# A change to a kernel

A Trainium2 kernel in raw Bass. Each change is traced through the code before it is run; then its result is given, and at the end why.

## The inputs

From the reference program:

~~~python
D_MODEL = 1024
BATCH = 1
SEQ = 256
DEPTH = 2
DEC_BATCH = 8
DEC_SEQ = 4
PAST_LEN = 2048
PAGE_SIZE = 128
N_MIXERS = 2
N_MLSTM_LAYERS = (DEPTH + 1) // 2
N_NSA_LAYERS = DEPTH // 2
NORM_EPS = 1e-6
M_HEADS = 8
M_DK = D_MODEL // 16
M_DV = D_MODEL // M_HEADS
M_CHUNK = 64
M_PROJ = 2 * M_HEADS * M_DK + 2 * M_HEADS * M_DV + 2 * M_HEADS
A_HEADS = 16
A_KV = 4
A_REP = A_HEADS // A_KV
A_DH = D_MODEL // A_HEADS
ROT_DIM = A_DH // 4
ROPE_THETA = 500000.0
CMP_STRIDE = 16
CMP_LEN = 2 * CMP_STRIDE
CMP_HID = A_DH
SEL_BLK = 64
N_SEL = 16
WINDOW = 512
SEL_QBLK = 64
WIN_QBLK = 128
A_QW = A_HEADS * A_DH
A_KVW = 3 * 2 * A_KV * A_DH
A_PROJ = A_QW + A_KVW + 3 * A_HEADS
ATTN_SCALE = A_DH ** -0.5
P_HEADS = 8
P_NKEYS = 128
P_EXPERTS = P_NKEYS * P_NKEYS
P_QDIM = 256
P_TOPK = 16
P_TOK_BLK = 256
kernel_name = 'hybrid_mlstm_nsa_peer_step'
~~~

## The kernel

This version passes the check below. Parts that the changes do not touch are left out, as marked.

~~~python
from contextlib import ExitStack
import numpy as np
import concourse.bass as bass
from concourse import mybir
F32 = mybir.dt.float32
I32 = mybir.dt.int32
U32 = mybir.dt.uint32
ALU = mybir.AluOpType
ACT = mybir.ActivationFunctionType
AX = mybir.AxisListType
P = 128
D = 1024
DC = D // P
# ... lines 14 to 17 left out
TILES = [(0, 128), (128, 128), (256, NDEC)]
NT = len(TILES)
# ... lines 20 to 32 left out
def constants():
# ... lines 34 to 42 left out
    put("ident", np.eye(P))
# ... lines 44 to 48 left out
    put("last", (i == P - 1)[:, None] * np.ones((1, P)))
# ... lines 50 to 75 left out
    put("stack32", [[float(p % NDEC == t) for t in range(NDEC)] for p in range(P)])
    head = ("tri", "tri_dec", "mask", "mask_dec", "sel_head", "last", "last_dec", "last_state", "seq_q", "seq_k",
# ... lines 78 to 85 left out
HEAD = ("tri", "tri_dec", "mask", "mask_dec", "sel_head", "last", "last_dec", "last_state", "seq_q", "seq_k",
# ... lines 87 to 124 left out
def norm_stage(nc, name, M, gain_b, gain_in, h):
    with Stage(nc, name) as st:
# ... lines 127 to 134 left out
        groups = [(t, g) for t in range(NT) for g in range(DC // 4)]
        with nc.Block() as block:
            @block.vector
            def _(dve):
                step = Chain(dve, vec)
                for t, (_, n) in enumerate(TILES):
# ... lines 141 to 145 left out
                for t, (_, n) in enumerate(TILES):
# ... lines 147 to 152 left out
            def _(pe):
                for k, (t, g) in enumerate(groups):
# ... lines 155 to 158 left out
                    for c in range(4):
                        mm = pe.transpose(tr[k % 4][:, c, 0:n], h[0:n, t, (4 * g + c) * P:(4 * g + c + 1) * P],
                                          M.ident[0:n, 0:n])
                    mm.then_inc(turned, 1)
            @block.scalar
            def _(act):
                for t, (_, n) in enumerate(TILES):
                    act.wait_ge(mean_ready, t + 1)
                    act.activation(ss[0:n, t:t + 1], ss[0:n, NT + t:NT + t + 1], ACT.Sqrt).then_inc(root_ready, 1)
                for k, (t, g) in enumerate(groups):
# ... lines 169 to 174 left out
def project_stage(nc, name, M, weight, jobs, gain, loads, keep, banks, beside):
    w_view = weight.rearrange("(c p) n -> p c n", p=P)
    with Stage(nc, name) as st:
# ... lines 178 to 181 left out
        def load(sp, j):
            col, n, _, _ = jobs[j]
            sp.dma_start(w[:, j % WRING, :, 0:n], w_view[:, :, col:col + n]).then_inc(w_in[j % WRING], 16)
# ... lines 185 to 195 left out
        for j, (col, n, kind, dst) in enumerate(jobs):
# ... lines 197 to 199 left out
        with nc.Block() as block:
# ... lines 201 to 209 left out
            def _(pe):
                for q, (j, k) in enumerate(outs):
# ... lines 212 to 229 left out
            def _(act):
                for q, (j, k) in enumerate(outs):
                    _, n, kind, dst = jobs[j]
                    place, func, scale = dst(k)
# ... lines 234 to 239 left out
                    act.activation(place, src, func, scale=scale).then_inc(stored, 1)
                    beside.act(act, q)
class GateChain:
# ... lines 243 to 248 left out
    def __init__(self, st, M, gates, bias, k_T, m_nat, m_T, loads_done):
        self.M, self.gates, self.bias, self.k_T, self.m_nat, self.m_T = M, gates, bias, k_T, m_nat, m_T
# ... lines 251 to 270 left out
        (self.vec, self.sca, self.az_ready, self.l_ready, self.mm, self.cp, self.arg_ready, self.w_ready, self.kn_mm,
         self.kn_cp, self.prep, self.biased, self.spread_out) = (st.sem(n) for n in (
             "g_vec", "g_sca", "az_ready", "l_ready", "gate_mm", "gate_cp", "arg_ready", "w_ready", "kn_mm", "kn_cp",
             "prep", "biased", "spread_out"))
        self.tri = [M.c("tri"), M.c("tri"), M.c("tri_dec")]
        self.last = [M.c("last"), M.c("last"), M.c("last_dec")]
    def turn(self, pe, t):
# ... lines 278 to 280 left out
        for c in range(4):
            mm = pe.transpose(self.ps[0:n, c * P:(c + 1) * P], self.k_T[:, c, t0:t0 + n], self.M.ident[:, :])
        mm.then_inc(self.kn_mm, 1)
    def product(self, pe, t, k):
        n, ps, ident = TILES[t][1], self.ps, self.M.ident
# ... lines 286 to 290 left out
        elif k == 1:
            mm = pe.transpose(ps[0:MH, 0:n], self.g[0:n, t, :], ident[0:n, 0:n])
        elif k == 2:
            mm = pe.transpose(ps[0:n, 0:MH], self.top_T[:, t, 0:n], ident[0:MH, 0:MH])
        elif k == 3:
            mm = pe.matmul(ps[0:n, 0:MH], self.last[t][0:n, 0:n], self.top[0:n, t, :], start=True, stop=True)
        elif k == 4:
            mm = pe.transpose(ps[0:MH, 0:n], self.m_all[0:n, t, :], ident[0:n, 0:n])
        elif k == 5:
            mm = pe.matmul(ps[0:n, 0:MH], self.last[t][0:n, 0:n], self.m_all[0:n, t, :], start=True, stop=True)
        else:
            pe.wait_ge(self.w_ready, t + 1)
            if t < 2:
                mm = pe.matmul(ps[:, 0:MH], self.M.c("last"), self.w_all[:, 0, t, :], start=True, stop=True)
# ... lines 305 to 316 left out
    def weights(self, act, t):
        n = TILES[t][1]
        act.wait_ge(self.arg_ready, t + 1)
        act.activation(self.w_all[0:n, :, t, :], self.arg[0:n, :, t, :], ACT.Exp).then_inc(self.w_ready, 1)
    def act(self, act, q):
        if q == self.TURN_AT:
            act.wait_ge(self.az_ready, 1)
            act.activation(self.z[:, 2], self.z[:, 1], ACT.Exp, scale=-1.0).then_inc(self.sca, 1)
# ... lines 325 to 328 left out
    def answer(self, dve, step, t, k):
# ... lines 330 to 336 left out
        elif k == 2:
# ... lines 338 to 348 left out
            if t:
                self.spread(dve, t)
# ... lines 351 to 363 left out
        elif k == 7:
# ... lines 365 to 368 left out
            dve.wait_ge(self.w_ready, t + 1)
# ... lines 370 to 373 left out
    def spread(self, dve, t):
        n = TILES[t][1]
        if t == 2:
            dve.wait_ge(self.biased, 2)
        dve.tensor_tensor(self.by_head[:, t % 2, :, 0:n], self.ntop_T[:, t, None, 0:n].to_broadcast([MH, MH, n]),
                          self.M.ident[0:MH, 0:MH, None].to_broadcast([MH, MH, n]), ALU.mult).then_inc(self.spread_out, 1)
    def dve(self, dve, stored):
# ... lines 381 to 395 left out
        for t, (t0, n) in enumerate(TILES):
# ... lines 397 to 404 left out
def mlstm_stage(nc, M, I, O, hid, w_out, w_out_in):
    with Stage(nc, "mx") as outer:
# ... lines 407 to 458 left out
        with Stage(nc, "mr") as st:
# ... lines 460 to 482 left out
            pooled, spread, gained, kws_ready = (st.sem(n) for n in ("pooled", "spread", "gained", "kws_ready"))
            cm = {n: M.c(n) for n in ("tri", "tri_dec", "mask", "mask_dec", "sel_head", "last", "last_dec",
# ... lines 485 to 487 left out
            with nc.Block() as block:
                @block.tensor
                def _(pe):
                    pe.wait_ge(loads_done, 16 * LOADS)
                    def biases(t, half):
# ... lines 493 to 500 left out
                        pe.matmul(out, M.ident[0:n, 0:n], mask[t][0:n, None, 0:n].to_broadcast([n, 4, n]), start=False,
                                  stop=True).then_inc(biased, 1)
                    biases(0, 0)
                    for t, (t0, n) in enumerate(TILES):
# ... lines 505 to 512 left out
                        if t == 2:
                            pe.wait_ge(spread, 1)
# ... lines 515 to 551 left out
                    pe.transpose(ps_a[0:5 * MH, 0:P], norm_cols[:], M.ident).then_inc(rows_turned, 1)
                @block.gpsimd
                def _(pool):
# ... lines 555 to 564 left out
                    pool.nop().then_inc(spread, 1)
                    pool.wait_ge(loads_done, 16 * LOADS)
                    for t, (_, n) in enumerate(TILES):
# ... lines 568 to 575 left out
                def carry_of(act, t, h):
# ... lines 577 to 579 left out
                    act.activation(carry[0:n, u % 2, :], ps_n[u % 2][0:n, 2 * P:2 * P + VW], ACT.Copy,
                                   scale=w_all[0:n, 0, t, h:h + 1]).then_inc(carried, 1)
                @block.scalar
                def _(act):
# ... lines 584 to 588 left out
                    for t, (t0, n) in enumerate(TILES):
# ... lines 590 to 608 left out
                def _(dve):
# ... lines 610 to 636 left out
                    def weigh(u):
                        n = TILES[u // MH][1]
                        dve.wait_ge(weighed, u + 1)
                        dve.wait_ge(scored, u + 1)
                        if u >= 2:
                            dve.wait_ge(summed, u - 1)
                        dve.tensor_tensor(PT[0:n, u % 2, 0:n], ps_s[u % 2][0:n, 0:n], W[0:n, u % 2, 0:n],
                                          ALU.mult).then_inc(probs, 1)
                    chain.spread(dve, 0)
                    chain.answer(dve, step, 0, GP)
                    for t, (t0, n) in enumerate(TILES):
                        if t + 1 < NT:
                            chain.answer(dve, step, t + 1, 0)
                        weigh(t * MH)
                        for h in range(MH):
                            u = t * MH + h
                            hp, hb = h // 2, 64 * (h % 2)
                            if h + 1 < MH:
                                weigh(u + 1)
# ... lines 656 to 720 left out
GRP = 4
RU, RV = 9, 9
COLS = [P, P, P // 4]
NCOL = sum(COLS)
COL0 = [0, P, 2 * P]
# ... lines 726 to 731 left out
SLOTS = 6
# ... lines 733 to 741 left out
def first_beat(slot):
    return 2 * slot + min(max(slot - BRISK[0], 0), BRISK[1] - BRISK[0]) + max(slot - DENSE, 0)
def beats_of(slot):
    return range(first_beat(slot), first_beat(slot + 1))
# ... lines 746 to 756 left out
def tick(clock, work, slot):
    for beat in beats_of(slot):
        clock.now = beat
        next(work, None)
# ... lines 761 to 774 left out
class Shared:
    def __init__(self, nc, st, M, I, O, h, idx, gate, quarter_idx, added):
        self.nc, self.M, self.I, self.O, self.h, self.idx, self.gate = nc, M, I, O, h, idx, gate
# ... lines 778 to 782 left out
        self.side = st.ps("side", [P, 4, 512])
        self.bank = [self.side[:, i] for i in range(4)]
# ... lines 785 to 828 left out
    def norm_turn(self, pe, i, t, g):
        n = TILES[t][1]
        pe.wait_ge(self.h_ready, i + 1)
        for c in range(4):
            mm = pe.transpose(self.bank[g][:, c * n:(c + 1) * n],
                              self.h[0:n, t, (4 * g + c) * P:(4 * g + c + 1) * P], self.M.ident[0:n, 0:n])
# ... lines 835 to 839 left out
class CachedBlocks:
    START = 38
    UNIT = 2 * CSTR
    TILES = 4
    def __init__(self, st, S, first, more):
        self.S, self.first = S, first
# ... lines 846 to 863 left out
        I = self.S.I
# ... lines 865 to 870 left out
        with self.S.nc.allow_non_contiguous_dma(reason="128 biases"):
# ... lines 872 to 886 left out
    def turn(self, pe, q):
# ... lines 888 to 893 left out
        for l in range(2):
            for a in range(2):
                mm = pe.transpose(self.bank[q % 4][:, (2 * l + a) * P:(2 * l + a + 1) * P], tile[:, k, l, c, a, :],
                                  self.S.M.ident)
# ... lines 898 to 947 left out
    def squash(self, act, b, c):
        act.wait_ge(self.pre_ready, 2 * b + c + 1)
        act.activation(self.hid[:, c, :, 0:N_CMP], self.pre[:, c, :, 0:N_CMP], ACT.Gelu, bias=self.b1[:, c:c + 1]
# ... lines 951 to 989 left out
NP_JOBS = [(AQW + br * 2 * GD, WB) for br in range(3)] + [(AQW + AKVW, 3 * AH), (0, WB), (WB, WB)]
NP_AT = [[0, 9, 18, 27, 29, 38], [0, 6, 12, 18, 20, 26]]
NP_LEN = [6, 6, 6, 2, 6, 6]
class Projection:
    def __init__(self, st, S):
        self.S = S
# ... lines 996 to 1011 left out
    def side(self, t):
        return 0 if t < 2 else 1
    def pe(self, pe, at, beat, t):
        S, s, n = self.S, t // 2, TILES[t][1]
        yield from S.norm_pe(pe, at, beat, 2 * t + 3, t)
        w0 = beat + 8
        for j, (_, cols) in enumerate(NP_JOBS):
# ... lines 1019 to 1034 left out
    def turn(self, pe, t, k):
        S, n = self.S, TILES[t][1]
# ... lines 1037 to 1042 left out
        for r in range(4):
# ... lines 1044 to 1047 left out
            mm = pe.transpose(S.bank[k % 2][:, r * n:(r + 1) * n], src, S.M.ident[0:n, 0:n])
        mm.then_inc(self.turned, 1)
    def act(self, act, at, beat, t):
        S, s, n, t0 = self.S, t // 2, TILES[t][1], TILES[t][0]
# ... lines 1052 to 1054 left out
        for j, (_, cols) in enumerate(NP_JOBS):
# ... lines 1056 to 1075 left out
    def copy(self, act, t, k):
        S, s, n, t0 = self.S, t // 2, TILES[t][1], TILES[t][0]
# ... lines 1078 to 1084 left out
        act.activation(dst, src, ACT.Copy, scale=ADH ** -0.5 if k < 2 else 1.0).then_inc(self.copied, 1)
    def rotate(self, dve, step, t, x):
# ... lines 1087 to 1092 left out
        for k, (a, b) in enumerate(((x1, cos), (x2, sin), (x2, cos), (x1, sin))):
# ... lines 1094 to 1102 left out
        S, s, n = self.S, t // 2, TILES[t][1]
# ... lines 1104 to 1118 left out
    def load(self, sp, t, k):
        w_in = self.S.I["nsa_w_in"][0].rearrange("(c p) n -> p c n", p=P)
        col, cols = NP_JOBS[k]
        sp.dma_start(self.ring[t // 2][:, k % 2, :, 0:cols], w_in[:, :, col:col + cols]).then_inc(self.S.w_in[k % 2], 16)
    def put_rows(self, sp, t, br):
        S, n, t0, O = self.S, TILES[t][1], TILES[t][0], self.S.O
# ... lines 1125 to 1138 left out
        S, n = self.S, TILES[t][1]
# ... lines 1140 to 1149 left out
class PromptWork:
    def __init__(self, st, S, proj):
        self.S, self.proj = S, proj
# ... lines 1153 to 1193 left out
    def compress_pe(self, pe, at, beat, t):
        S, n = self.S, 8 * (t + 1)
        for e in range(2):
# ... lines 1197 to 1201 left out
            for c in range(2):
                for kk in range(4):
                    for l in range(2):
                        for a in range(2):
                            at0 = (((c * 4 + kk) * 2 + l) * 2 + a) * n
                            mm = pe.transpose(S.bank[e][:, at0:at0 + n], tile[:, kk, l, c, a, :], S.M.ident[0:n, 0:n])
# ... lines 1208 to 1234 left out
    def compressed_pe(self, pe, at, beat, t):
        S, n = self.S, 8 * t + 7
        q_T, ident = self.proj.q_T[0], S.M.ident
# ... lines 1238 to 1245 left out
        for k in range(4):
# ... lines 1247 to 1251 left out
            for c in range(4):
                mm = pe.transpose(S.bank[1 + k % 2][0:n, c * P:(c + 1) * P], self.cs[:, 4 * k + c, 0:n], ident)
# ... lines 1254 to 1264 left out
    def scores(self, pe, t, u, half):
        S, nk = self.S, P * (t + 1)
# ... lines 1267 to 1273 left out
        s = S.side[:, 0:2].rearrange("p a b -> p (a b)")
        for r in range(AR) if t == 0 else (2 * half, 2 * half + 1):
            pe.matmul(s[:, r * nk:(r + 1) * nk], self.proj.q_T[0][d0:d0 + ADH, g // 2, r, :],
                      self.proj.k_T[d0:d0 + ADH, br - 1, g // 2, 0:nk], start=True, stop=False)
            mm = pe.matmul(s[:, (r + 1) * nk - P:(r + 1) * nk], S.M.ident, S.M.c("causal"), start=False, stop=True)
        if t == 0 or half == 1:
            mm.then_inc(self.scored, 1)
    def turn_e(self, pe, t, u, kt):
        S, nk = self.S, P * (t + 1)
# ... lines 1283 to 1286 left out
        for r in range(AR):
            mm = pe.transpose(S.bank[2][:, r * P:(r + 1) * P], self.e[:, r * nk + kt * P:r * nk + (kt + 1) * P],
                              S.M.ident)
        mm.then_inc(self.e_turned, 1)
    def values(self, pe, t, u):
        S = self.S
# ... lines 1293 to 1322 left out
    def out_pe(self, pe, at, beat, t):
        S = self.S
        for g in range(2):
            yield from at(beat + g)
            pe.wait_ge(self.stored, 8 * t + 8)
            for c in range(4):
                mm = pe.transpose(S.bank[g][:, c * P:(c + 1) * P], self.proj.q[:, (4 * g + c) * P:(4 * g + c + 1) * P],
                                  S.M.ident)
# ... lines 1331 to 1362 left out
    def compress_act(self, act, at, beat, t):
        S, n = self.S, 8 * (t + 1)
# ... lines 1365 to 1373 left out
        for c in range(2):
            act.activation(self.by_block(self.hid, n)[:, AG * c:AG * c + AG, 0:n - 1],
                           self.by_block(self.pre, n)[:, AG * c:AG * c + AG, 0:n - 1], ACT.Gelu,
# ... lines 1377 to 1383 left out
        S, n = self.S, 8 * (t + 1)
# ... lines 1385 to 1393 left out
        S, n = self.S, 8 * t + 7
# ... lines 1395 to 1403 left out
        S, n = self.S, 8 * t + 7
# ... lines 1405 to 1428 left out
    def exps(self, act, t, u):
        S, nk = self.S, P * (t + 1)
# ... lines 1431 to 1435 left out
        s = S.side[:, 0:2].rearrange("p a b -> p (a b)")
# ... lines 1437 to 1463 left out
    def maxima(self, dve, t, u):
        S, nk = self.S, P * (t + 1)
# ... lines 1466 to 1468 left out
        dve.tensor_reduce(self.nmax[:, u % 2], S.side[:, 0:2].rearrange("p a b -> p (a b)")[:, 0:AR * nk].rearrange(
# ... lines 1470 to 1497 left out
        S = self.S
# ... lines 1499 to 1511 left out
        S = self.S
# ... lines 1513 to 1525 left out
        S, proj, n = self.S, self.proj, 8 * (t + 1)
        I = S.I
# ... lines 1528 to 1537 left out
        with S.nc.allow_non_contiguous_dma(reason="128 biases"):
# ... lines 1539 to 1562 left out
class Ranks:
    def __init__(self, st, S):
        self.S = S
# ... lines 1566 to 1588 left out
    def top16(self, dve, values, top, index, groups, chunk):
        vec, n0 = self.vec[0], self.vec[1]
        self.vec[1] = n0 + 5 * groups
        for s in range(5):
            for k in range(groups):
                if s:
                    dve.wait_ge(vec, n0 + (s - 1) * groups + k + 1)
# ... lines 1596 to 1605 left out
        dve.wait_ge(vec, n0 + 5 * groups)
# ... lines 1607 to 1635 left out
    def gates(self, dve, r, n, col):
# ... lines 1637 to 1641 left out
        self.step(dve, dve.tensor_tensor(self.S.gate[:, col:col + n * PTOP].rearrange("p (h k) -> p h k", h=n), e, share,
                                         ALU.mult))
    def dve(self, dve, at, beat, r, n, scored, col, sc, chunk):
        yield from at(beat)
        b = beat
        for _ in self.rank(dve, r, n, scored, sc, chunk):
# ... lines 1648 to 1650 left out
        self.gates(dve, r, n, col)
# ... lines 1652 to 1654 left out
    def place(self, pool, at, beat, r, n, col, chunk):
# ... lines 1656 to 1672 left out
        step(pool.tensor_copy(self.S.idx[:, col:col + n * PTOP].rearrange("p (h k) -> p h k", h=n), part[:, 0, 0:n]))
        pool.nop().then_inc(self.placed, 1)
class RouteWork:
    def __init__(self, st, S, proj, ranks):
        self.S, self.proj, self.ranks = S, proj, ranks
# ... lines 1678 to 1686 left out
    def passes(self, beat, t):
        chunk = self.CHUNK[t]
        span = self.ranks.late(4, chunk) + 3
        return [(beat + self.RANK + span * m, LAYER0_RANKS + 2 * t + m, COL0[t] + 64 * m, chunk) for m in range(2)]
    def length(self, t):
        return self.RANK + 2 * self.ranks.late(4, self.CHUNK[t]) + 8
    def turn_keys(self, pe, k):
        S = self.S
# ... lines 1695 to 1699 left out
        for c in range(4):
            mm = pe.transpose(S.bank[k % 2][:, c * P:(c + 1) * P], self.keys[:, 4 * k + c, :], S.M.ident)
        mm.then_inc(self.keys_turned, 1)
    def pe(self, pe, at, beat, t):
        S = self.S
# ... lines 1705 to 1731 left out
        S = self.S
# ... lines 1733 to 1748 left out
        S = self.S
# ... lines 1750 to 1770 left out
        for first, r, _, chunk in self.passes(beat, t):
            yield from self.ranks.act(act, at, first, r, 4, chunk)
        S.leave(act, self.ranks.expd, LAYER0_RANKS + 2 * t + 2)
    def dve(self, dve, at, step, beat, t):
        S = self.S
# ... lines 1776 to 1778 left out
        for m, (first, r, col, chunk) in enumerate(self.passes(beat, t)):
            yield from self.ranks.dve(dve, at, first, r, 4, 2 * NJ + 1 + NJ * t + 2 * m + 2, col, self.ranks.sc, chunk)
    def pool(self, pool, at, beat, t):
        for first, r, col, chunk in self.passes(beat, t):
            yield from self.ranks.place(pool, at, first, r, 4, col, chunk)
        self.S.leave(pool, self.ranks.placed, LAYER0_RANKS + 2 * t + 2)
    def sync(self, sp, t):
        S, I = self.S, self.S.I
# ... lines 1787 to 1793 left out
class DecodeWork:
# ... lines 1795 to 1798 left out
        self.S, self.proj, self.ranks, self.M, self.I, self.h = S, proj, ranks, S.M, S.I, S.h
        self.beat = beat
# ... lines 1801 to 1855 left out
    def last(self, p):
        return PARTS[p][2] == (3 if PARTS[p][0] == 0 else 0)
    def news(self, p):
        return sum(self.last(i) for i in range(p + 1))
    def pool(self, pool, at):
        cached = self.I["cache_sel_kv"][0].rearrange("a (n l) c g d -> (a n) (l c g d)", l=PTOK)
        def load(p):
            _, u, q = PARTS[p]
            for b2 in range(2):
                slot = (2 * p + b2) % SLOTS
                pool.indirect_dma_start(self.rows[:, slot, :], None, cached, bass.IndirectOffsetOnAxis(
                    ap=self.S.quarter_idx[:, q, 2 * u + b2:2 * u + b2 + 1], axis=0)).then_inc(self.landed[slot], 16)
# ... lines 1868 to 1879 left out
    def blocks_pe(self, pe, at):
        S, M = self.S, self.M
        ps, ps_o = self.bank[0], self.bank[1]
        for u in range(4):
# ... lines 1884 to 1898 left out
            pe.transpose(self.bank[2][:, 0:P], self.p[:], M.ident).then_inc(self.b_turned, 1)
# ... lines 1900 to 1905 left out
    def turn(self, pe, p, k):
        e, b2, a = 4 * p + k, k // 2, k % 2
        slot = (2 * p + b2) % SLOTS
        if a == 0:
            if PARTS[p][0] == 0:
                pe.wait_ge(self.landed[slot], 16 * ((2 * p + b2) // SLOTS + 1))
            else:
                pe.wait_ge(self.window_in[slot], 16 * ((2 * (p - 16) + b2) // SLOTS + 1))
# ... lines 1914 to 1917 left out
        for l in range(PTOK):
            mm = pe.transpose(self.turn_bank[e % 2][:, l * P:(l + 1) * P], self.tiles[:, slot, l, 0, a * P:(a + 1) * P],
                              self.M.ident)
# ... lines 1921 to 1930 left out
        br, u, _ = PARTS[p]
# ... lines 1932 to 1937 left out
    def turn_e(self, pe, p):
        pe.wait_ge(self.expd, p + 1)
        s = self.s[:, p % 2, :]
        if self.last(p):
            if p:
                pe.wait_ge(self.extracted, p)
            pe.transpose(self.bank[3][0:NDEC, GD:GD + P], s[:, PROWS:PROWS + NDEC], self.M.ident)
        for l in range(PTOK):
            mm = pe.transpose(self.bank[2][:, l * P:(l + 1) * P], s[:, l * P:(l + 1) * P], self.M.ident)
        mm.then_inc(self.e_turned, 1)
    def values(self, pe, p, half):
        br, u, _ = PARTS[p]
# ... lines 1950 to 1953 left out
        end = self.last(p)
# ... lines 1955 to 1965 left out
    def parts_pe(self, pe, at):
        n, period = len(PARTS), self.PB
        for beat in range(self.PART0, self.PART0 + period * n + 18):
# ... lines 1969 to 1981 left out
            if r == 8 and self.last(p):
                self.new_keys(pe, p)
    def out_pe(self, pe, at):
        M = self.M
        yield from at(self.OUT)
        pe.wait_ge(self.mixed, 1)
        for c in range(DC):
            mm = pe.transpose(self.bank[0][:, c * NDEC:(c + 1) * NDEC], self.parts[:, 0, c * P:(c + 1) * P],
                              M.ident[0:NDEC, 0:NDEC])
# ... lines 1991 to 2002 left out
        M = self.M
# ... lines 2004 to 2044 left out
    def parts_act(self, act, at):
        n, period = len(PARTS), self.PB
        for beat in range(self.PART0, self.PART0 + period * n + 15):
# ... lines 2048 to 2052 left out
            if r == 0 and 0 <= q < n:
# ... lines 2054 to 2056 left out
                if self.last(q):
# ... lines 2058 to 2061 left out
            if r == 0 and 0 <= q < n and self.last(q) and PARTS[q][0] == 0:
# ... lines 2063 to 2065 left out
            if r == 0 and 0 <= q < n:
                act.wait_ge(self.maxed, q + 1)
                width = PROWS + (NDEC if self.last(q) else 0)
# ... lines 2069 to 2072 left out
        M, S, ranks = self.M, self.S, self.ranks
# ... lines 2074 to 2106 left out
        M = self.M
# ... lines 2108 to 2153 left out
    def mask(self, dve, p):
        br, u, _ = PARTS[p]
# ... lines 2156 to 2168 left out
        if self.last(p):
# ... lines 2170 to 2172 left out
    def maxima(self, dve, p):
        width = PROWS + (NDEC if self.last(p) else 0)
# ... lines 2175 to 2193 left out
        br, u, _ = PARTS[p]
# ... lines 2195 to 2209 left out
    def parts_dve(self, dve, at, step):
        n, period = len(PARTS), self.PB
        for beat in range(self.PART0, self.PART0 + period * n + 17):
# ... lines 2213 to 2222 left out
            if r == 2 and 0 <= q < n and self.last(q):
                self.join_scales(dve, step, q)
            if r == 4 and 0 <= q < n and self.last(q):
                self.join_parts(dve, step, q)
    def dve(self, dve, at, step):
        M, S = self.M, self.S
# ... lines 2229 to 2253 left out
    def sync(self, sp):
        S, I, proj = self.S, self.I, self.proj
# ... lines 2256 to 2261 left out
        def load_window(p):
            _, u, _ = PARTS[p]
            sp.wait_ge(self.summed, p - 2)
            for b2 in range(2):
                slot = (2 * p + b2) % SLOTS
                sp.dma_start(self.rows[:, slot, :], window[2 * u + b2].rearrange("(n l) c g d -> n (l c g d)", l=PTOK)
                             ).then_inc(self.window_in[slot], 16)
# ... lines 2269 to 2304 left out
class FirstRoute:
    def __init__(self, st, S, ranks, keys, u_ring, v_ring, more, acc, w_out_in, d_scores):
        self.S, self.ranks, self.w_out_in = S, ranks, w_out_in
# ... lines 2308 to 2325 left out
        S, I = self.S, self.S.I
# ... lines 2327 to 2331 left out
    def turn_hid(self, pe, t, g):
        S, n = self.S, TILES[t][1]
        chunks = range(4 * g, 4 * g + 4) if t < 2 else range(DC)
        bank = self.bank[2 * t + g]
        for k, c in enumerate(chunks):
            mm = pe.transpose(bank[:, k * n:(k + 1) * n], S.h[0:n, t, c * P:(c + 1) * P], S.M.ident[0:n, 0:n])
# ... lines 2338 to 2344 left out
    def turn_keys(self, pe, k):
        for c in range(4):
            mm = pe.transpose(self.bank[k % 2][:, c * P:(c + 1) * P], self.keys[:, 4 * k + c, :], self.S.M.ident)
# ... lines 2348 to 2378 left out
        S, sc_copied = self.S, self.ranks.sc_copied
# ... lines 2380 to 2479 left out
        S = self.S
# ... lines 2481 to 2498 left out
        for t in (1, 2):
            for g in range(2):
                t0, n = TILES[t]
                S.norm_copy(act, t, t, g, self.h_T[:, :, t0:t0 + n])
        self.ranks.softmax(act, 0, 4)
        act.wait_ge(self.added, 6)
    def act_rest(self, act):
        self.store_rest(act, 0)
        self.store(act, 3)
        for j in (2, 3):
            self.copy_scores(act, j)
        self.copy_scores_rest(act, 0)
        self.store_rest(act, 1)
        self.copy_scores_rest(act, 1)
    def side_act(self, act, at):
        S = self.S
        yield from at(8)
        self.store_rest(act, 2)
        yield from at(10)
        self.copy_scores_rest(act, 2)
        for j in range(1, 4):
            yield from at(10 + j)
            act.activation(S.h[NDEC * j:NDEC * j + NDEC, NT - 1, :], S.h[0:NDEC, NT - 1, :], ACT.Copy)
        yield from at(17)
        self.store_rest(act, 3)
        yield from at(19)
        self.copy_scores_rest(act, 3)
        act.activation(self.sc[4], self.bank[1].rearrange("p (c k) -> p c k", c=4), ACT.Copy
                       ).then_inc(self.ranks.sc_copied, 1)
        S.leave(act, self.ranks.sc_copied, 2 * NJ + 1)
    def add(self, dve, t):
        n = TILES[t][1]
        for a in range(2):
            dve.wait_ge(self.summed, 2 * t + a + 1)
            x = self.S.M.x[0:n, t, a * WB:(a + 1) * WB]
            dve.tensor_tensor(x, self.bank[(6, 2, 4)[t] + a][0:n, :], x, ALU.add).then_inc(self.added, 1)
        dve.wait_ge(self.added, 2 * t + 2)
    def dve(self, dve, step):
        S = self.S
        self.add(dve, 0)
        S.norm_square(dve, step, 0, 0)
        S.norm_scale(dve, step, 0, 0, self.gain)
        for k, _ in enumerate(self.ranks.rank(dve, 0, 4, 2, self.sc[0], 4)):
            if k == self.MIDDLE:
                for t in (1, 2):
                    self.add(dve, t)
                    S.norm_square(dve, step, t, t)
            if k == self.MIDDLE + 1:
                for t in (1, 2):
                    S.norm_scale(dve, step, t, t, self.gain)
        self.ranks.gates(dve, 0, 4, COL0[0])
    MIDDLE = 12
    PASSES = [(0, 4, COL0[0]), (1, 4, COL0[0] + 64), (2, 4, COL0[1]), (3, 4, COL0[1] + 64), (4, 2, COL0[2])]
    SCORED = [2, 4, 6, 8, 9]
    def beat(self, r):
        return 1 + 39 * (r - 1)
    def side_dve(self, dve, at):
        for r, n, col in self.PASSES[1:]:
            yield from self.ranks.dve(dve, at, self.beat(r), r, n, self.SCORED[r], col, self.sc[r], 2)
    def softmaxes(self, act, at):
        for r, n, col in self.PASSES[1:]:
            yield from self.ranks.act(act, at, self.beat(r), r, n, 2)
    def pool(self, pool):
        for _ in self.ranks.place(pool, now, 0, 0, 4, COL0[0], 2):
            pass
    def side_pool(self, pool, at):
        for r, n, col in self.PASSES[1:]:
            yield from self.ranks.place(pool, at, self.beat(r), r, n, col, 2)
class SideWork:
    def __init__(self, st, S, u_ring, v_ring, more, acc, w_out_in):
        self.S = S
        q_blk = st.sb("q_blk", [P, DEC_B, 2, 2 * AR * DEC_S])
        d_scores = inside(q_blk[:].rearrange("p b a j -> p (b a j)"), 0, [P, 4, P])
        self.proj = Projection(st, S)
        self.prompt = PromptWork(st, S, self.proj)
        self.ranks = Ranks(st, S)
        self.route = RouteWork(st, S, self.proj, self.ranks)
        keys = (self.route.keys_in, self.route.keys_turned, self.route.keys_copied)
        self.first = FirstRoute(st, S, self.ranks, keys, u_ring, v_ring, more, acc, w_out_in, d_scores)
        self.cached = CachedBlocks(st, S, self.first, [more[:, 0], more[:, 1]])
# ... lines 2579 to 2585 stand in the diff
        self.decode = DecodeWork(st, S, self.proj, self.ranks, max(beat, first_beat(DENSE)), q_blk, more[:, 0])
    def pool(self, pool, at):
        yield from together(self.first.side_pool(pool, at), self.cached.pool(pool, at))
        for t, (_, second) in enumerate(self.beats):
            yield from self.route.pool(pool, at, second, t)
        yield from self.decode.pool(pool, at)
    def pe(self, pe, at):
        yield from self.first.side_pe(pe, at)
        yield from self.cached.pe(pe, at)
        for t, (first, second) in enumerate(self.beats):
            yield from self.prompt.pe(pe, at, first, t)
            yield from self.route.pe(pe, at, second, t)
        yield from self.decode.pe(pe, at)
    def act(self, act, at):
        yield from together(in_turn(self.first.side_act(act, at), self.cached.act(act, at)),
                            self.first.softmaxes(act, at))
        for t, (first, second) in enumerate(self.beats):
            yield from self.prompt.act(act, at, first, t)
            yield from self.route.act(act, at, second, t)
        yield from self.decode.act(act, at)
    def dve(self, dve, at, step):
        S = self.S
        S.leave(dve, S.h_ready, 3)
        yield from together(self.first.side_dve(dve, at), self.cached.dve(dve, at))
        dve.wait_ge(self.ranks.placed, LAYER0_RANKS)
        S.leave(dve, self.cached.pre_ready, 2 * DEC_B)
        for t, (first, second) in enumerate(self.beats):
            yield from self.prompt.dve(dve, at, step, first, t)
            yield from self.route.dve(dve, at, step, second, t)
        yield from self.decode.dve(dve, at, step)
    def sync(self, sp):
        self.first.sync(sp)
        self.cached.load_weights(sp)
        for t in range(2):
            self.prompt.sync(sp, t, self.ranks, self.route, self.cached.turned)
            self.route.sync(sp, t)
        self.decode.sync(sp)
SHARES = ((0, (3,)), (160, (1, 3)), (300, (3,)), (398, (1, 3)), (488, ()), (582, (1, 3)), (782, ()), (846, (3,)),
          (960, (1, 2, 3)), (1164, ()), (1248, (1, 3)))
def share_of(slot):
    beat = beats_of(slot)[0]
    for first, some in reversed(SHARES):
        if beat >= first:
            return some
def weave_stage(nc, M, I, O, h, idx, gate, quarter_idx, u_ring, w_out_in):
    u_table = I["peer_u"].rearrange("l e d -> (l e) d")
    v_table = I["peer_v"].rearrange("l e d -> (l e) d")
    runs = [(layer, t) for layer in range(2) for t in range(NT)]
    groups = [(s, layer, t, COL0[t] + GRP * j, j == 0, j == COLS[t] // GRP - 1)
              for s, (layer, t) in enumerate(runs) for j in range(COLS[t] // GRP)]
    NGRP, NU = len(groups), len(groups) * GRP
# ... lines 2637 to 2643 stand in the diff
        dot = st.sb("dot", [P, 2, GRP])
        gelu = st.sb("gelu", [P, 2, GRP])
        w = st.sb("w", [P, 2, GRP])
        diag = st.sb("diag", [P, 2 * GRP, P])
        acc = st.ps("acc", [P, 2, 512])
        more = st.ps("more", [P, 2, 512])
        u_in = [st.sem(f"u_in{i}") for i in range(RU)]
        v_in = [st.sem(f"v_in{i}") for i in range(RV)]
        dotted, gelu_ready, w_ready = (st.sem(n) for n in ("dotted", "gelu_ready", "w_ready"))
        folded = st.sem("folded")
        diag_ready, applied, added = (st.sem(n) for n in ("diag_ready", "applied", "added"))
        work = SideWork(st, Shared(nc, st, M, I, O, h, idx, gate, quarter_idx, added),
                        u_ring, v_ring, more, acc, w_out_in)
        with nc.Block() as block:
            @block.sync
            def _(sp):
                work.sync(sp)
            @block.gpsimd
            def _(pool):
                clock = Clock()
                side = work.pool(pool, clock.at)
                def load_u(i):
                    _, layer, _, col, _, _ = groups[i // GRP]
                    col += i % GRP
                    if i >= RU:
                        pool.wait_ge(dotted, i - RU + 1)
                    pool.indirect_dma_start(u[:, i % RU, :], None, u_table,
                                            bass.IndirectOffsetOnAxis(ap=idx[:, col:col + 1], axis=0),
                                            element_offset=layer * PK * PK * D).then_inc(u_in[i % RU], 16)
                def load_v(i):
                    _, layer, _, col, _, _ = groups[i // GRP]
                    col += i % GRP
                    if i == 0:
                        pool.wait_ge(work.first.projected, 5)
                    if i == RV - 1:
                        pool.wait_ge(work.first.scored, NJ)
                    if i >= RV:
                        if shared[i - RV]:
                            pool.wait_ge(folded, on_dve[i - RV + 1])
                        else:
                            pool.wait_ge(applied, on_pe[i - RV + 1])
                    pool.indirect_dma_start(vrow[:, i % RV, :], None, v_table,
                                            bass.IndirectOffsetOnAxis(ap=idx[:, col:col + 1], axis=0),
                                            element_offset=layer * PK * PK * D).then_inc(v_in[i % RV], 16)
                work.first.pool(pool)
                pool.wait_ge(work.first.summed, 6)
                for i in range(NU + LAG):
                    if i < NU:
                        load_u(i)
                    if i >= LAG:
                        load_v(i - LAG)
                    if i >= RU:
                        tick(clock, side, i - RU)
            @block.vector
            def _(dve):
                clock = Clock()
                step = Chain(dve, work.vec)
                work.first.dve(dve, step)
                side = work.dve(dve, clock.at, step)
                def weigh(g):
                    s, _, _, col, first, _ = groups[g]
# ... lines 2705 to 2710 stand in the diff
                        for k in range(GRP):
                            fold(g - 1, k)
                    if first and s:
                        collect(s - 1, g)
                def fold(g, k):
                    t, i = groups[g][2], GRP * g + k
                    if not shared[i]:
# ... lines 2718 to 2723 stand in the diff
                                             in1=M.x[:, t, :], op0=ALU.mult, op1=ALU.add).then_inc(folded, 1)
                def collect(s, g):
                    t = runs[s][1]
                    n = TILES[t][1]
                    if t < 2:
                        dve.wait_ge(folded, on_dve[GRP * g])
                    dve.wait_ge(applied, on_pe[GRP * g])
                    dve.tensor_tensor(M.x[0:n, t, :].rearrange("p (a b) -> p a b", a=2), acc[0:n],
# ... lines 2732 to 2738 stand in the diff
                        dve.wait_ge(u_in[i % RU], 16 * (i // RU + 1))
                        if g >= 2 and k == 0:
                            dve.wait_ge(gelu_ready, g - 1)
                        if first and k == 0:
                            dve.wait_ge(work.S.h_ready, (1, 2, 3, 5, 7, 9)[s])
                            if s == 2:
                                dve.wait_ge(work.ranks.sc_copied, 2 * NJ + 1)
                            if s == 5:
# ... lines 2747 to 2755 stand in the diff
                collect(len(runs) - 1, NGRP)
            @block.scalar
            def _(act):
                clock = Clock()
                side = work.act(act, clock.at)
                work.first.act(act)
# ... lines 2762 to 2788 stand in the diff
                    if first and s:
                        pe.wait_ge(added, s)
                    for k in range(GRP):
                        i = GRP * g + k
                        if not shared[i]:
                            q = on_pe[i]
                            pe.wait_ge(diag_ready, q + 1)
                            pe.wait_ge(v_in[i % RV], 16 * (i // RV + 1))
                            for a in range(2):
                                mm = pe.matmul(acc[0:n, a, :], diag[:, q % (2 * GRP), 0:n],
                                               vrow[:, i % RV, a * 512:a * 512 + 512],
# ... lines 2800 to 2806 stand in the diff
        self.h_T = None
        self.const = stack.enter_context(nc.sbuf_tensor("const", [P, CONST.shape[1] - HEAD_COLS], F32))
        self.head = None
        self.ident = view(self.const, "ident")
    def c(self, name, rows=None):
        return view(self.head if name in HEAD else self.const, name, rows)
def load_stage(nc, M, I, quarter_idx):
    with Stage(nc, "ld") as st:
        pages = st.sb("pages", [NPAGE, DEC_B], I32)
        pages_f = st.sb("pages_f", [NPAGE, DEC_B])
        row_f = st.sb("row_f", [P, DEC_B])
        ps_rows = st.ps("ps_rows", [P, DEC_B])
        pages_in, pages_ready, rows_ready, vec = (st.sem(n) for n in ("pages_in", "pages_ready", "rows_ready", "vec"))
        loaded = st.sem("loaded")
        cleared = st.sem("cleared")
        with nc.Block() as block:
            @block.vector
            def _(dve):
                dve.memset(M.x[:, NT - 1, :], 0.0).then_inc(cleared, 1)
                step = Chain(dve, vec)
                dve.wait_ge(pages_in, 16)
                dve.tensor_copy(pages_f[:], pages[:]).then_inc(pages_ready, 1)
                dve.wait_ge(rows_ready, 1)
                step(dve.scalar_tensor_tensor(out=row_f[:], in0=ps_rows[:], scalar=float(PAGE // CSTR),
                                              in1=M.c("pos16"), op0=ALU.mult, op1=ALU.add))
                for e in range(4):
                    step(dve.tensor_scalar(quarter_idx[:, e, :], row_f[:], 4.0, float(e), ALU.mult, ALU.add))
            @block.scalar
            def _(act):
                with nc.allow_non_contiguous_dma(reason="128 page numbers"):
                    act.dma_start(pages[:], I["page_table"].rearrange("b k -> k b")).then_inc(pages_in, 16)
            @block.tensor
            def _(pe):
                pe.wait_ge(pages_ready, 1)
                pe.wait_ge(loaded, 64)
                pe.matmul(ps_rows[:], M.c("page_rep"), pages_f[:], start=True, stop=True).then_inc(rows_ready, 1)
            @block.sync
            def _(sp):
                sp.dma_start(M.x[:, 0:2, :], I["x_prompt"][0].rearrange("(t p) d -> p t d", p=P)).then_inc(loaded, 16)
                sp.wait_ge(cleared, 1)
                sp.dma_start(M.x[0:NDEC, 2, :], I["x_sample"].rearrange("b s d -> (b s) d")).then_inc(loaded, 16)
                sp.dma_start(M.const[:], I["const"][:, HEAD_COLS:]).then_inc(loaded, 16)
                sp.dma_start(M.head[:], I["const"][:, 0:HEAD_COLS]).then_inc(loaded, 16)
                sp.wait_ge(loaded, 64)
def final_stage(nc, M, I, O):
    with Stage(nc, "fi") as st:
        gain_b = st.sb("gain", [P, D])
        y = st.sb("y", [P, NT, D])
        sq = st.sb("sq", [P, 2, D])
        ss = st.sb("ss", [P, 3, NT])
        gain_in, vec, mean_ready, root_ready, y_ready, saved = (
            st.sem(n) for n in ("gain_in", "vec", "mean_ready", "root_ready", "y_ready", "saved"))
        with nc.Block() as block:
            @block.sync
            def _(sp):
                sp.dma_start(gain_b[:], I["norm_final"].partition_broadcast(P)).then_inc(gain_in, 16)
                for t, (t0, n) in enumerate(TILES):
                    sp.wait_ge(y_ready, t + 1)
                    out = O["y_p"][0, t0:t0 + n] if t < 2 else O["y_s"].rearrange("b s d -> (b s) d")
                    sp.dma_start(out, y[0:n, t, :]).then_inc(saved, 16)
                sp.wait_ge(saved, 16 * NT)
            @block.scalar
            def _(act):
                for t, (_, n) in enumerate(TILES):
                    act.wait_ge(mean_ready, t + 1)
                    act.activation(ss[0:n, 0, t:t + 1], ss[0:n, 1, t:t + 1], ACT.Sqrt).then_inc(root_ready, 1)
            @block.vector
            def _(dve):
                step = Chain(dve, vec)
                for t, (_, n) in enumerate(TILES):
                    step(dve.tensor_tensor_reduce(sq[0:n, t % 2, :], M.x[0:n, t, :], M.x[0:n, t, :], 1.0, 0.0,
                                                  ALU.mult, ALU.add, ss[0:n, 0, t:t + 1]))
                    dve.tensor_scalar(ss[0:n, 1, t:t + 1], ss[0:n, 0, t:t + 1], 1.0 / D, EPS,
                                      ALU.mult, ALU.add).then_inc(mean_ready, 1)
                dve.wait_ge(gain_in, 16)
                for t, (_, n) in enumerate(TILES):
                    dve.wait_ge(root_ready, t + 1)
                    step(dve.reciprocal(ss[0:n, 2, t:t + 1], ss[0:n, 0, t:t + 1]))
                    dve.scalar_tensor_tensor(out=y[0:n, t, :], in0=M.x[0:n, t, :], scalar=ss[0:n, 2, t:t + 1],
                                             in1=gain_b[0:n, :], op0=ALU.mult, op1=ALU.mult).then_inc(y_ready, 1)
def program(nc, I, O):
    with ExitStack() as stack:
        M = Memory(nc, stack)
# ... lines 2890 to 2915 left out
    arrays, I, O = {}, {}, {}
# ... lines 2917 to 2919 left out
        I[name] = nc.dram_tensor(f"in_{name}_dram", a.shape, mybir.dt.from_np(a.dtype), kind="ExternalInput").ap()
# ... lines 2921 to 2925 left out
~~~

## The check

Each version is built for the chip and then run in the instruction-level simulator with its race detector on. The run must end, and the outputs must be finite and agree with the reference within bounds. A version can fail by a data race, a semaphore race, a deadlock, NaN or inf, wrong values, a read of memory that it has not written, or a refusal by the build. The simulator fills memory that was never written with NaN and refuses most reads of bytes that still belong to an earlier tile. The race detector takes semaphore waits and drains, with what follows from them, as order. Queue order serves between TensorE's matmuls and transposes, except in the row-tile case below; on another engine it does not order a compute instruction's write after an earlier compute instruction's read, whatever the distance. It also counts as data races, when nothing orders them, two engines on one PSUM bank and 32-partition quadrant, reads included; two matmuls from different row tiles of one tiling mode into one bank and quadrant; and two Pool instructions in which different Q7 cores both read or both write the same 16 partitions, the cores being counted from each operand's start partition. A wait on an engine's compute instruction covers its earlier compute instructions. Most reads of SBUF or PSUM bytes last written under another tensor's name are refused, padding included.

## Change 1, to the kernel above

~~~diff
--- before.py
+++ after.py
@@ -2579,7 +2579,7 @@
         self.vec = st.sem("side_vec")
         self.beats, beat = [], 0
         for t in range(2):
-            beat = max(beat, first_beat(COL0[t] + P + GRP) + 4)
+            beat = max(beat, first_beat(COL0[t] + P + 2 * GRP) + 4)
             self.beats.append((beat, beat + self.prompt.length(t) + 2))
             beat = self.beats[t][1] + self.route.length(t) + 8
         assert self.beats[0][0] >= self.cached.START + DEC_B * self.cached.UNIT + 10
@@ -2637,7 +2637,7 @@
     shared = [groups[i // GRP][2] < 2 and i % GRP in share_of(i - i % GRP) for i in range(NU)]
     on_pe = [i - sum(shared[0:i]) for i in range(NU + 1)]
     on_dve = [sum(shared[0:i]) for i in range(NU + 1)]
-    LAG = 6
+    LAG = 10
     with Stage(nc, "g") as st:
         v_ring = st.sb("vrow", [P, RV * D])
         u, vrow = inside(u_ring, 0, [P, RU, D]), inside(v_ring, 0, [P, RV, D])
@@ -2705,6 +2705,8 @@
                     dve.wait_ge(gelu_ready, g + 1)
                     if g >= 2:
                         dve.wait_ge(diag_ready, on_pe[GRP * (g - 1)])
+                        if on_dve[GRP * (g - 1)]:
+                            dve.wait_ge(folded, on_dve[GRP * (g - 1)])
                     dve.tensor_tensor(w[:, g % 2, :], gelu[:, g % 2, :], gate[:, col:col + GRP], ALU.mult
                                       ).then_inc(w_ready, 1)
                     if g:
@@ -2718,6 +2720,7 @@
                         return
                     n = on_dve[i]
                     dve.wait_ge(v_in[i % RV], 16 * (i // RV + 1))
+                    dve.wait_ge(w_ready, g + 1)
                     if n:
                         dve.wait_ge(folded, n)
                     dve.scalar_tensor_tensor(out=M.x[:, t, :], in0=vrow[:, i % RV, :], scalar=w[:, g % 2, k:k + 1],
@@ -2732,7 +2735,7 @@
                                       M.x[0:n, t, :].rearrange("p (a b) -> p a b", a=2), ALU.add).then_inc(added, 1)
                 for g, (s, _, t, col, first, last) in enumerate(groups):
                     if first and g:
-                        weigh(g - 1)
+                        weigh(g - 2)
                     for k in range(GRP):
                         i = GRP * g + k
                         row = u[:, i % RU, :]
@@ -2747,9 +2750,10 @@
                                 dve.wait_ge(work.decode.packed, 3)
                         dve.tensor_tensor_reduce(row, row, h[:, t, :], 1.0, 0.0, ALU.mult, ALU.add,
                                                  dot[:, g % 2, k:k + 1]).then_inc(dotted, 1)
-                        if g and k == 0 and not first:
-                            weigh(g - 1)
+                        if g >= 2 and k == 0 and not first:
+                            weigh(g - 2)
                         tick(clock, side, i)
+                weigh(NGRP - 2)
                 weigh(NGRP - 1)
                 for k in range(GRP):
                     fold(NGRP - 1, k)
@@ -2762,27 +2766,31 @@
                 work.first.act_rest(act)
                 for slot in range(GRP):
                     tick(clock, side, slot)
-                for g, (s, _, t, col, first, last) in enumerate(groups):
-                    base = M.ident if t < 2 else M.c("stack32")
-                    n = TILES[t][1]
-                    act.wait_ge(dotted, GRP * (g + 1))
-                    act.activation(gelu[:, g % 2, :], dot[:, g % 2, :], ACT.Gelu).then_inc(gelu_ready, 1)
-                    act.wait_ge(w_ready, g + 1)
+                def spread(i):
+                    t = groups[i // GRP][2]
+                    base, n, q = M.ident if t < 2 else M.c("stack32"), TILES[t][1], on_pe[i]
+                    if q >= 2 * GRP:
+                        act.wait_ge(applied, q - 2 * GRP + 1)
+                    act.activation(diag[:, q % (2 * GRP), 0:n], base, ACT.Copy,
+                                   scale=w[:, i // GRP % 2, i % GRP:i % GRP + 1]).then_inc(diag_ready, 1)
+                for g in range(NGRP + 1):
+                    if g < NGRP:
+                        s, _, _, _, _, last = groups[g]
+                        act.wait_ge(dotted, GRP * (g + 1))
+                        act.activation(gelu[:, g % 2, :], dot[:, g % 2, :], ACT.Gelu).then_inc(gelu_ready, 1)
+                    if g:
+                        act.wait_ge(w_ready, g)
                     for k in range(GRP):
                         i = GRP * g + k
-                        if not shared[i]:
-                            q = on_pe[i]
-                            if q >= 2 * GRP:
-                                act.wait_ge(applied, q - 2 * GRP + 1)
-                            act.activation(diag[:, q % (2 * GRP), 0:n], base, ACT.Copy, scale=w[:, g % 2, k:k + 1]
-                                           ).then_inc(diag_ready, 1)
+                        if g and not shared[i - GRP]:
+                            spread(i - GRP)
                         tick(clock, side, i + GRP)
             @block.tensor
             def _(pe):
                 clock = Clock()
                 work.first.pe(pe)
                 side = work.pe(pe, clock.at)
-                for slot in range(GRP + 1):
+                for slot in range(2 * GRP + 1):
                     tick(clock, side, slot)
                 for g, (s, _, t, col, first, last) in enumerate(groups):
                     n = TILES[t][1]
@@ -2800,7 +2808,7 @@
                                                start=first and on_pe[i] == on_pe[GRP * g],
                                                stop=last and all(shared[i + 1:GRP * g + GRP]))
                             mm.then_inc(applied, 1)
-                        tick(clock, side, i + GRP + 1)
+                        tick(clock, side, i + 2 * GRP + 1)
 class Memory:
     def __init__(self, nc, stack):
         self.x = stack.enter_context(nc.sbuf_tensor("x", [P, NT, D], F32))
~~~

### Trace

1. The hunks in order.
- `beats`: the lower bound on the start of layer-1 side work moves from `first_beat(COL0[t]+P+4)+4` to `first_beat(COL0[t]+P+8)+4`.
- `LAG` goes from 6 to 10, so `load_v` is issued later. It uses `vrow` (9 slots) and `v_in`.
- `weigh` gains a wait on `folded` before it writes `w`.
- `fold` gains a wait on `w_ready`.
- DVE loop: `weigh(g-1)` becomes `weigh(g-2)`, and `weigh(NGRP-2)` is added at the tail.
- ACT loop: the diagonals move one iteration later through `spread`, with `range(NGRP+1)`.
- PE: side ticks run `2*GRP+1` slots ahead instead of `GRP+1`.
No tensor or operand form is new. NU = 2*(128+128+32) = 576 and NGRP = 144.

2. Is each `weigh` called exactly once, in order? At g=0 and g=1 no call is made. At g=2, `weigh(0)` comes after dot 8. At g=32 (`first`), `weigh(30)` precedes dot 128. At g=33 it is `weigh(31)`, and at g=34 `weigh(32)`. At g=143 it is `weigh(141)`, then the tail issues 142 and 143. The sequence is complete.

3. Can `gelu[:, g%2]` be overwritten before `weigh(g-2)` reads it? ACT iteration g-1 executes `act.wait_ge(w_ready, g-1)`, which covers `weigh(0..g-2)`. The gelu of group g follows. For g=2, iteration 1 waits for `w_ready` 1, which is `weigh(0)`. Closed. `gelu` is read after `gelu_ready >= g+1`.

4. Can `dot[:, g%2]` be overwritten while ACT reads it? At k=0 of group g, DVE waits for `gelu_ready >= g-1`, meaning gelus 0..g-2 are done. Group g reuses the half of g-2. Closed.

5. `w[:, g%2]` has two readers from group g-2. The ACT diagonals are covered by `diag_ready >= on_pe[4(g-1)]`. The folds of g-2 are issued inside `weigh(g-1)` and covered by the new `folded >= on_dve[4(g-1)]`. In `weigh(g)` the folds of g-1 use the other half, and `w_ready >= g` orders that half's write before the scalar read. The Trainium skill's Vector page says a same-engine read-after-write needs a semaphore, and this wait is one. At the tail, `fold(143,k)` has t=2 and is never shared, so it returns.

6. Does the wait graph close on itself around `w_ready`? ACT iteration g waits for `w_ready` g, from `weigh(g-1)` in DVE group g+1. That group needs `gelu_ready` g, given in iteration g-1, and `weigh(g-1)` needs the same count. Its `diag_ready` target covers groups up to g-3, spread by iteration g-2. No cycle arises. At the end, iteration 143 gives `gelu_ready` 144 and waits for `w_ready` 143 (`weigh(142)`). Iteration 144 waits for `w_ready` 144 (`weigh(143)`), which needs only `gelu_ready` 144 and diagonals through group 141. It drains. At g=144 `groups[g]` is skipped, and `spread(i-4)` reaches at most 575.

7. Diagonal ring of 8: `spread` waits for `applied >= q-7`. With nothing shared, item i-8 is needed. PE reaches it after ticking slots to i. ACT, at i=4(g-1)+k, has ticked to i+7. PE therefore asks nothing of ACT beyond what is issued.

8. The `vrow` ring with LAG=10: `load_v(i)` follows `load_u(i+10)`, which waits for `dotted >= i+2`. `load_v` also waits for row i-9. Take i=4g-1, the last row that `fold(g-1)` needs: the pool iteration is 4g+9 and its u wait is `dotted >= 4g+1`, while DVE at `weigh(g)` has dotted at least 4g+8. Row 4g-10 belongs to group g-3, folded in `weigh(g-2)` or applied from diagonals of iteration g-2. Reuse is guarded by `on_dve[i-RV+1]` or `on_pe[i-RV+1]`, both including row i-9. First trip: `load_v(0)` is at iteration 10, and `load_v(9)` waits for row 0. The last is iteration 585, `load_v(575)`. Closed.

9. Does a run boundary deadlock? At g=72 (s=3), `weigh(70)` runs first, then dot 288 waits for `h_ready` 5. ACT can finish iteration 71, since `w_ready` 71 is given, and ticks to slot 291. PE can apply group 70 and tick to 283+9=292. Pool passes `load_u(296)` with `dotted` 288 and ticks to 287. Group 70's last row 283 is loaded at iteration 293. All three reach as far as the replaced schedule did: PE 287+5=292, ACT 291. The wait can be met on this evidence.

10. `collect` and the side schedule: `weigh(32)` collects run 0 in group 34, before tick 136. The new start is `first_beat(128+8)+4`, at or after slot 136. For t=1, `weigh(64)` falls at slot 264 and COL0[1]+128+8 is 264. Run 2 is collected in `weigh(72)` at slot 296. The decode beat lies after t=1's prompt and route work, which starts no earlier than slot 264. The prompt and route lengths and `DENSE` are left out, so the margin above 296 is not computed.

11. `acc`: the first matmul of run s waits for `added >= s`, which the collect of s-1 gives. That collect waits for `applied >= on_pe[4g]`. Before tick 4g+8 PE has already issued all of group g-1, so its extra side lead does not stand between the collect and those matmuls.

12. Could PE side slots 5 to 8, now before group 0, block it? ACT ticks to slot 7 before the diagonals of group 0. DVE ticks to 7 before `weigh(0)`, and nothing in `weigh(0)` waits for PE side work. If a PE tick of slot 8 needed same-slot DVE work, DVE reaches tick 8 after `weigh(0)` without PE's group 0. Closed.

13. Are layer-1 `idx` columns written before `load_u`? `load_u(288)` follows pool tick 278, `load_u(416)` tick 406, `load_u(544)` tick 534. Side work starts four slots later, about 8 to 12 beats. `length`, `late` and the constants are left out, so the slack is not computable. The assertion on `beats[0][0]` only becomes easier. For the overwrite, layer 0's `load_v(127)` is at iteration 137, before the tick of slot 129, while placement starts no earlier than slot 136.

14. Forecast: the ring and semaphore counts close for the first, middle and last groups. The riskiest new access is the rewrite of `w[:, g%2]` against the folds of g-2, closed by `dve.wait_ge(folded, on_dve[GRP * (g - 1)])`. The residual risk is the shifted side schedule missing an `idx` deadline. No printed line shows that, so a pass is expected.

Verdict before the run: it passes the check (chance of passing: 84 in 100).

### Result

The version passed the check. It also gave the right result on a Trainium2 chip.

## Why change 1 passed

A near version failed with a data race:

~~~text
RaceCondition: Single-core race (core 0)
READ(g_w) without proper synchronization with prior op WRITE(g_w) which is DVE instruction #2828, but this READ is only synchronized with DVE instructions through #2825.
Prior Instruction I-11850 : DVE TensorTensor wait:S[g_folded]>=187 out=[dt.float32@g_w_set:[[8, 128], [1, 4]]] in=[dt.float32@g_gelu_set:[[8, 128], [1, 4]], dt.float32@f_gate_set+240:[[288, 128], [1, 4]]] op=AluOpType.mult  update:S[g_w_ready]++1
[cut]
~~~

From that version to this one:

~~~diff
--- before.py
+++ after.py
@@ -2721,4 +2721,5 @@
                     n = on_dve[i]
                     dve.wait_ge(v_in[i % RV], 16 * (i // RV + 1))
+                    dve.wait_ge(w_ready, g + 1)
                     if n:
                         dve.wait_ge(folded, n)
~~~

The easiest break is the DVE fold that reads the scalar `w[:, g % 2, k:k + 1]` after an earlier DVE `weigh` wrote it. `weigh(g)` calls `fold(g - 1, k)`, which needs the write made by `weigh(g - 1)`, so `w_ready` must be at least g.

In the passing kernel before the change, ACT gave that order indirectly. It waited for `w_ready` g in iteration g-1, before issuing gelu g. `dve.wait_ge(gelu_ready, g + 1)` in `weigh(g)` therefore implied that write. After the change ACT waits only for `w_ready` g-1 before gelu g, so the implied order reaches only `weigh(g - 2)`. The added `dve.wait_ge(w_ready, g + 1)` in `fold`, where g is the folded group, restores it.

The near version lacks exactly that line. Its message names a READ of `g_w` not ordered after the DVE TensorTensor that updates `g_w_ready`. The reader is likely the fold's `scalar_tensor_tensor`, since the message does not print it. That write's own `wait:S[g_folded]>=187` protects the reverse direction, overwriting after old folds, and cannot order the later read.

The rule comes from the message and from the Trainium skill's Vector engine page: queue order does not make a DVE read-after-write safe, and a `[P,1]` scalar operand can be read stale.

The trace in hindsight. The forecast was right. Step 5 decided it: it puts both directions of `w` under their waits, including `w_ready >= g` for folds of g-1. It does not notice that delaying ACT's `w_ready` wait removed the older indirect order, and step 14 ranks the `folded` wait as riskiest, while the near run concerns the other one.

Step 6 is false where `weigh(143)` "needs only `gelu_ready` 144 and diagonals through group 141": it also waits for `folded >= on_dve[568]`. Those folds are issued earlier, so the drain still holds.

Steps 10 and 13 left margins open on left-out lengths and constants. The pass settles that the shifted side schedule neither stalled nor missed its `idx` columns in the checked run; it does not give the slack.

To carry over. When a software pipeline moves one engine's wait a stage later, list every read on another engine that was ordered only through that wait, same-engine reads of a just-written scalar operand included, and check that each is still ordered after the producer's write by a wait, direct or indirect, or an explicit drain.
